# A change to a kernel

A Trainium2 kernel in Tile. Each change is traced through the code before it is run; then its result is given, and at the end why.

## The inputs

From the reference program:

~~~python
D_MODEL = 2048
BATCH = 1
SEQ = 256
DEPTH = 1
PLE_DIM = 256
R_HEADS = 16
R_HEAD = 64
R_WIDTH = R_HEADS * R_HEAD
DECAY_LORA = 64
AAA_LORA = 64
GATE_LORA = 160
R_GN_EPS = 64e-5
RWKV_COLS = 3 * R_WIDTH + DECAY_LORA + AAA_LORA + GATE_LORA
M_HEADS = 8
M_QK = 64
M_V = 128
M_WIDTH = M_HEADS * M_V
CONV_K = 4
CHUNK = 128
M_NORM_EPS = 1e-6
MLSTM_COLS = 2 * M_HEADS * M_QK + 2 * M_WIDTH + 2 * M_HEADS
GATE_COLS = 2 * D_MODEL
IN_COLS = RWKV_COLS + MLSTM_COLS + GATE_COLS
N_GROUPS = 4
EXPERTS_PER_GROUP = 8
N_EXPERTS = N_GROUPS * EXPERTS_PER_GROUP
TOP_K = 2
D_EXPERT = 512
MOE_BLOCK = 128
LN_EPS = 1e-5
ALPHA = (2 * DEPTH) ** 0.25
BETA = (8 * DEPTH) ** -0.25
kernel_name = 'hybrid_rwkv7_mlstm_hmoe_block'
F32 = jnp.float32
~~~

The reference program's inputs, by name, type and shape:

~~~text
x: float32 [1, 256, 2048]
p: float32 [1, 1, 256, 256]
w_in: float32 [1, 2048, 10544]
mu_shift: float32 [1, 3360]
w0: float32 [1, 1024]
w_w2: float32 [1, 64, 1024]
a0: float32 [1, 1024]
w_a2: float32 [1, 64, 1024]
w_g2: float32 [1, 160, 1024]
k_k: float32 [1, 1024]
k_a: float32 [1, 1024]
r_k: float32 [1, 16, 64]
lnx_w: float32 [1, 1024]
lnx_b: float32 [1, 1024]
conv_w: float32 [1, 4, 1024]
conv_b: float32 [1, 1024]
i_bias: float32 [1, 8]
f_bias: float32 [1, 8]
mh_w: float32 [1, 1024]
b_gate: float32 [1, 4096]
w_br: float32 [1, 1024, 2048]
w_bm: float32 [1, 1024, 2048]
w_out: float32 [1, 2048, 2048]
ln1_w: float32 [1, 2048]
ln1_b: float32 [1, 2048]
w_rg: float32 [1, 2048, 4]
b_rg: float32 [1, 4]
w_re: float32 [1, 2048, 32]
b_re: float32 [1, 32]
w_gate: float32 [1, 32, 2048, 512]
w_up: float32 [1, 32, 2048, 512]
w_down: float32 [1, 32, 512, 2048]
w_pg: float32 [1, 2048, 2048]
w_ple: float32 [1, 256, 2048]
ln2_w: float32 [1, 2048]
ln2_b: float32 [1, 2048]
~~~

## The kernel

This version passes the check below. Parts that the changes do not touch are left out, as marked.

~~~python
import math
from contextlib import ExitStack
import numpy as np
import concourse.bass as bass
import concourse.tile as tile
from concourse import mybir
from concourse._compat import with_exitstack
FT = mybir.dt.float32
FR = mybir.dt.float32r
I32 = mybir.dt.int32
AF = mybir.ActivationFunctionType
OP = mybir.AluOpType
AX = mybir.AxisListType
ENG = mybir.EngineType
D = 2048
T = 256
NE = 32
ALPHA = 2.0 ** 0.25
CDEC = math.exp(-0.5)
_VEC = {}
_n = 0
for _name, _w in (("mu_r", 8), ("mu_k", 8), ("mu_v", 8), ("mu_l", 3), ("w0", 8), ("a0", 8), ("k_k", 8),
                  ("k_a", 8), ("r_k", 8), ("lnx_w", 8), ("lnx_b", 8), ("cw0", 8), ("cw1", 8), ("cw2", 8),
                  ("cw3", 8), ("conv_b", 8), ("mh_w", 8), ("b_gate", 32)):
    _VEC[_name] = _n
    _n += _w
NVEC = _n
_CST = {}
_n = 0
for _name, _w in (("ident", 128), ("tris", 128), ("tri", 128), ("blk", 128), ("ones", 128),
                  ("io32", 32), ("eye32", 32), ("eye64", 64), ("nm1", 64), ("nm1t", 64), ("lv", 320)):
    _CST[_name] = _n
    _n += _w
NCST = _n
def _constants():
    c = np.zeros((128, NCST), np.float32)
    p = np.arange(128)[:, None]
    j = np.arange(128)[None, :]
    def put(name, a):
        c[:, _CST[name]:_CST[name] + a.shape[1]] = a
    put("ident", p == j)
    put("tri", p <= j)
    put("tris", p < j)
    put("blk", (p // 64) == (j // 64))
    put("ones", np.ones((128, 128)))
    i = p % 64
    k = np.arange(64)[None, :]
    put("eye64", i == k)
    put("nm1", -1.0 * ((i % 2 == 1) & (k == i - 1)))
    put("nm1t", -1.0 * ((k % 2 == 1) & (i == k - 1)))
    put("lv", np.concatenate([((i // b) % 2 == 1) & (k // b == i // b - 1) for b in (2, 4, 8, 16, 32)], 1))
    put("eye32", p % 32 == np.arange(32)[None, :])
    put("io32", np.broadcast_to(np.arange(32) - 1.0e4, (128, 32)))
    return c
def _selectors():
    s = np.zeros((8, 8, 128), np.float32)
    for h in range(8):
        s[h, h, :] = 1.0
    return s.reshape(8, 1024)
PG_AT = (-1, 0, 1, 4, 5, 8, 9, 12, 13, 16)
NPG = 206
AHEAD = 4
PLE_K = 11
LN2_POOL = (0, 1, 3, 5)
HOOK_GU, HOOK_LN, HOOK_IT = (-10, -5, 0, 5), 10, 15
Y_M1, Y_TG = (0, 1), (0, 1)
Y_PRO = (1, 1, 1, 2, 1, 1, 2, 2, 1, 1, 1, 1, 1, 2, 1, 2)
def _carve(t, off, *dims, p0=0, p1=128):
    n = int(np.prod(dims))
    ap = t[p0:p1, off:off + n]
    if len(dims) > 1:
        names = "abcde"[:len(dims)]
        ap = ap.rearrange("p (%s) -> p %s" % (" ".join(names), " ".join(names)),
                          **{m: d for m, d in zip(names, dims)})
    return ap
@with_exitstack
def hybrid_block(ctx: ExitStack, tc: tile.TileContext, xt, xp, vec, cst, sel8, rows, ln1c, pt, w_lora, w_rkv, w_qk,
                 w_mv, w_o, w_gt, lw, lg1, w_br, w_bm, w_out, ifb, w_rt, b_rt, w_gate, w_up, w_down, w_pg, out,
                 dbg=None):
    nc = tc.nc
    pe, act, dve, pool, sp = nc.tensor, nc.scalar, nc.vector, nc.gpsimd, nc.sync
    mm = pe.matmul
    sb = ctx.enter_context(tc.tile_pool(name="sb", bufs=1))
    ps = ctx.enter_context(tc.tile_pool(name="ps", bufs=1, space=bass.MemoryType.PSUM))
    ctx.enter_context(tc.manual_schedule())
    def dump(name, ap):
        if dbg is not None and name in dbg:
            sp.dma_start(dbg[name], ap)
    def bank2():
        return ps.tile([128, 2, 512], FT, name="dps", tag="d", bufs=2)
    def bank():
        return ps.tile([128, 512], FT, name="mps", tag="m", bufs=4)
    def big(i, dt=FT):
        return sb.tile([128, 4096], dt, name=f"B{i}", tag=f"B{i}")
    B = [big(i, FR if i in (2, 7, 8, 9) else FT) for i in range(12)]
    M = sb.tile([128, 1024], FT, name="M")
    C = sb.tile([128, NCST], FT, name="C")
    V = sb.tile([128, NVEC], FT, name="V")
    V1 = sb.tile([128, 35], FT, name="V1")
    sm = sb.tile([128, 160], FT, name="sm")
    def passing(dt=FT):
        return sb.tile([128, 1280], dt, name="R", tag="R")
    R0 = passing()
    def cst_(name, w=None, o=0):
        return C[:, _CST[name] + o:_CST[name] + o + (w or 128)]
    def v_(name, i):
        return V[:, _VEC[name] + i:_VEC[name] + i + 1]
    ident = cst_("ident")
    bdmask = cst_("tris", 256).bitcast(I32)
    xh = _carve(B[8], 0, 16, 256)
    xl = _carve(B[9], 0, 16, 256)
    wraw = [_carve(B[6], 1024 * i, 2, 512) for i in range(4)]
    wh = [_carve(B[7], 512 * i, 512) for i in range(4)]
    wl = [_carve(B[7], 2048 + 512 * i, 512) for i in range(4)]
    xraw = _carve(B[3], 0, 16, 256)
    eps_r = sm[:, 0:1]
    eps_m = sm[:, 1:2]
    eps_l = sm[:, 2:3]
    one_c = sm[:, 3:4]
    dve.memset(eps_r, 64e-5)
    dve.memset(eps_m, 1e-6)
    dve.memset(eps_l, 1e-5)
    dve.memset(one_c, 1.0)
    lwt = _carve(M, 0, 512)
    lg1t = _carve(M, 512, 256, p1=32)
    zl = _carve(M, 768, 256)
    zg0 = _carve(R0, 0, 256)
    zg1 = _carve(R0, 256, 256, p1=32)
    units = []
    loads, subs, between, at_step = [], [], {}, {}
    state = {"dma": 0, "split": 0, "sub": 0, "ps": None}
    def unit(kind, srcs, nk, ncol, mv, evac):
        u = len(units)
        units.append((kind, nk, ncol, mv, evac))
        for k in range(0, nk, 2):
            loads.append([s[:, k:k + 2, :] for s in srcs])
            subs.extend([(u, k, len(loads) - 1), (u, k + 1, len(loads) - 1)])
    def issue(n):
        while state["dma"] < min(n, len(loads)):
            i = state["dma"]
            o = 0
            for s in loads[i]:
                w = s.shape[-1]
                sp.dma_start(wraw[i % 4][:, :, o:o + w], s)
                o += w
            state["dma"] += 1
            if i in between:
                between[i]()
    def split(n):
        while state["split"] < min(n, len(subs)):
            i = state["split"]
            u, k, d = subs[i]
            ncol = units[u][2]
            src, h = wraw[d % 4][:, k % 2, :ncol], wh[i % 4][:, :ncol]
            act.activation(h, src, AF.Copy)
            dve.tensor_tensor(wl[i % 4][:, :ncol], src, h.bitcast(FT), op=OP.subtract)
            if k % 2 == 1:
                issue(d + 5)
            state["split"] += 1
    mixers, evacs = [], []
    clock = {"wait": 0}
    def empty(n=1, every=False):
        while n and evacs:
            try:
                next(evacs[0])
                n -= 1
            except StopIteration:
                evacs.pop(0)
        assert n or not evacs or not every
# ... lines 170 to 185 left out
    def drain():
        empty(100, True)
        while mixers:
            try:
                next(mixers[0])
            except StopIteration:
                mixers.pop(0)
    def run(hi):
        i = state["sub"]
        while i < len(subs) and subs[i][0] < hi:
            u, k, _ = subs[i]
            kind, nk, ncol, mv, evac = units[u]
            mh, ml = mv[0] if len(mv) == 1 else mv
            if i in at_step:
                at_step[i]()
            split(i + AHEAD)
            if k == 0:
                state["ps"] = bank2()
            pt_ = state["ps"]
            h, l = wh[i % 4], wl[i % 4]
            while mh is yrh and free["y"] < k // 2:
                advance()
            first, last = k == 0, k == nk - 1
            if kind == "T":
                n = ncol // 128
                for c in range(n):
                    o = pt_[:, c // 2, (c % 2) * 256:(c % 2) * 256 + 256]
                    cs_ = slice(c * 128, c * 128 + 128)
                    mm(o, h[:, cs_], mh[:, k, :], start=first and c % 2 == 0, stop=False)
                    mm(o, h[:, cs_], ml[:, k, :], start=False, stop=False)
                    mm(o, l[:, cs_], mh[:, k, :], start=False, stop=last and (c % 2 == 1 or c == n - 1))
            else:
                for tb in range(2):
                    o = pt_[:, tb, :]
                    ts_ = slice(tb * 128, tb * 128 + 128)
                    mm(o, mh[:, k, ts_], h, start=first, stop=False)
                    mm(o, ml[:, k, ts_], h, start=False, stop=False)
                    mm(o, mh[:, k, ts_], l, start=False, stop=last)
            if last:
                empty(100, True)
                evacs.append(evac(pt_))
            advance()
            i += 1
# ... lines 229 to 240 left out
    Q = _carve(F1, 1548, 2, 256)
    Kp = _carve(F1, 2060, 2, 256)
    PR = _carve(K1, 0, 2, 2, 2, 128)
# ... lines 244 to 247 left out
    QK = _carve(K1, 3072, 2, 256)
# ... lines 249 to 252 left out
    BA = _carve(K2, 0, 2, 4, 4, 128)
    TG = _carve(K0, 0, 2, 4, 2, 64)
# ... lines 255 to 262 left out
    free = {"zr": -1, "zv": -1, "Q": -1, "o": -1, "y": -1}
    def shift_mix(dst, src, mu, omu):
        act.activation(dst, src, AF.Identity, bias=0.0, scale=omu)
        dve.scalar_tensor_tensor(dst[:, 1:], src[:, :255], mu, dst[:, 1:], op0=OP.mult, op1=OP.add)
    def chunk_of(p_, c):
        return p_[:, c // 2, (c % 2) * 256:(c % 2) * 256 + 256]
    def vm(name, i):
        return v_(name, i), V1[:, _VEC[name] + i:_VEC[name] + i + 1]
    def evac_lora(p_):
        mu, omu = vm("mu_l", 0)
        shift_mix(zl, chunk_of(p_, 0), mu, omu)
        mu, omu = vm("mu_l", 1)
        shift_mix(zg0, chunk_of(p_, 1), mu, omu)
        mu, omu = vm("mu_l", 2)
        shift_mix(zg1, chunk_of(p_, 2)[:32], mu[:32], omu[:32])
        act.activation(igfg, chunk_of(p_, 2), AF.Copy)
        yield
        act.activation(zl[:64], zl[:64], AF.Tanh)
        act.activation(zg0, zg0, AF.Sigmoid)
        act.activation(zg1, zg1, AF.Sigmoid)
    def evac_rk(g):
        def f(p_):
            while free["zr"] < g - 1:
                yield
            for c in range(2):
                shift_mix(zr[:, c], chunk_of(p_, c), *vm("mu_r", 2 * g + c))
                yield
                shift_mix(zk[:, c], chunk_of(p_, 2 + c), *vm("mu_k", 2 * g + c))
                yield
            if g:
                mixers.append(rwkv(g))
        return f
    def evac_v(g):
        def f(p_):
            while free["zv"] < g - 1:
                yield
            for c in range(4):
                shift_mix(zv[:, c // 2, c % 2], chunk_of(p_, c), *vm("mu_v", 2 * g + c))
                yield
            if g == 0:
                mixers.append(rwkv(0))
        return f
    def pairs(out_, lhsT, rhs):
        for i in range(2):
            r = slice(64 * i, 64 * i + 64)
            mm(out_[r], lhsT[r], rhs[r], start=True, stop=True)
    def rwkv(g):
# ... lines 310 to 315 left out
        for c in range(2):
            o = slice(c * 256, c * 256 + 256)
            w = slice(c * 128, c * 128 + 128)
            w2 = slice(256 + c * 128, 384 + c * 128)
            mm(pw[:, o], lwt[:64, w], zl[:64], start=True, stop=True)
            mm(pa[:, o], lwt[64:, w], zl[64:], start=True, stop=True)
            mm(pg[:, o], lwt[:, w2], zg0, start=True, stop=False)
            mm(pg[:, o], lg1t[:, w], zg1, start=False, stop=True)
        for c in range(2):
            act.activation(cs[:, 2 * c:2 * c + 2, 1:], pw[:, c * 256:c * 256 + 256].rearrange(
# ... lines 326 to 380 left out
        for tb in range(2):
# ... lines 382 to 395 left out
        for tb in range(2):
            for c in range(2):
                for q in range(2):
                    pB = bank()
                    n = slice(64 * q, 64 * q + 64)
                    t = slice(tb * 128, tb * 128 + 128)
                    rhs = PR[n, c, tb].rearrange("p w t -> p (w t)")
                    mm(pB[:, :256], Kp[n, c, t], rhs, start=True, stop=True)
# ... lines 404 to 409 left out
        for h in range(8):
            tb, c, q = h // 4, (h // 2) % 2, h % 2
            n = slice(64 * q, 64 * q + 64)
            for i in range(2):
                r = slice(64 * i, 64 * i + 64)
                mm(pA[q][r, (h // 2) * 64:(h // 2) * 64 + 64], PR[n, c, tb, 0, r],
                   Q[n, c, tb * 128 + 64 * i:tb * 128 + 64 * i + 64], start=True, stop=True)
# ... lines 417 to 424 left out
        for i in range(2):
            r = slice(64 * i, 64 * i + 64)
            aef = BA[r, :, :, 2, r].rearrange("p s h n -> p (s h) n")
            dve.tensor_tensor(tgf[r, :, 1, :], aef, bc8(cst_("nm1t", 64)[r]), op=OP.mult)
        dve.tensor_tensor(tgf[:, :, 1, :], tgf[:, :, 1, :], bc8(cst_("eye64", 64)), op=OP.add)
        yield 2
        for lv in range(5):
            ml_ = cst_("lv", 64, lv * 64)[:, None, :].to_broadcast([128, 4, 64])
            for tb in range(2):
                pm = bank()
                for h in range(4):
                    for i in range(2):
                        r = slice(64 * i, 64 * i + 64)
                        mm(pm[r, h * 64:h * 64 + 64], BA[r, tb, h, 2, r], TG[r, tb, h, 0, :], start=True, stop=True)
                dve.tensor_tensor(M1[:, tb], pm[:, :256].rearrange("p (h n) -> p h n", h=4), ml_, op=OP.mult)
                yield Y_M1[tb]
            for tb in range(2):
                pt_ = bank()
                for h in range(4):
                    o = h * 128
                    pairs(pt_[:, o:o + 64], TG[:, tb, h, 1, :], M1[:, tb, h, :])
                    pairs(pt_[:, o + 64:o + 128], M1[:, tb, h, :], TG[:, tb, h, 1, :])
                tg = TG[:, tb].rearrange("p h w n -> p (h w n)")
                dve.tensor_tensor(tg, tg, pt_, op=OP.subtract)
                yield Y_TG[tb]
        lo, up = slice(0, 64), slice(64, 128)
        pm = bank()
        for tb in range(2):
# ... lines 453 to 460 left out
        for tb in range(2):
# ... lines 462 to 477 left out
        for c in range(2):
            for q in range(2):
                h = 2 * c + q
                o = pS[64 * q:64 * q + 64, c * 64:c * 64 + 64]
                mm(o, QK[:, 0, h * 64:h * 64 + 64], nS[:, 0, h, :], start=True, stop=False)
                mm(o, QK[:, 1, h * 64:h * 64 + 64], vN[:, 0, h * 64:h * 64 + 64], start=False, stop=True)
        for c in range(2):
            act.activation(S0[:, c], pS[:, c * 64:c * 64 + 64], AF.Copy, scale=scal[:, c:c + 1])
        pY = bank()
        for h in range(4):
            o = pY[:, h * 64:h * 64 + 64]
            mm(o, BA[:, 0, h, 1, :], vN[:, 0, h * 64:h * 64 + 64], start=True, stop=False)
            mm(o, BA[:, 0, h, 3, :], nS[:, 0, h, :], start=False, stop=True)
        norm([pY[:, :256].rearrange("p (h n) -> p h n", h=4)], 0)
        yield 2
        px = (bank(), bank())
        for c in range(2):
            for q in range(2):
                h, n = 2 * c + q, slice(64 * q, 64 * q + 64)
                o = px[q][:, c * 64:c * 64 + 64]
                mm(o, BA[:, 1, h, 0, :], vN[:, 1, h * 64:h * 64 + 64], start=True, stop=False)
                mm(o, PR[n, c, 1, 0, :], S0[n, c, :], start=False, stop=True)
        for q in range(2):
            act.activation(Xs[:, 1, q::2, :], px[q][:, :128].rearrange("p (c n) -> p c n", c=2), AF.Copy)
# ... lines 502 to 508 left out
        for c in range(2):
            for q in range(2):
                h, n = 2 * c + q, slice(64 * q, 64 * q + 64)
                o = pY[q][:, c * 64:c * 64 + 64]
                mm(o, BA[:, 1, h, 1, :], vN[:, 1, h * 64:h * 64 + 64], start=True, stop=False)
                mm(o, BA[:, 1, h, 3, :], nS[:, 1, h, :], start=False, stop=False)
                mm(o, PR[n, c, 1, 1, :], S0[n, c, :], start=False, stop=True)
        norm([pY[q][:, :128].rearrange("p (c n) -> p c n", c=2) for q in range(2)], 1)
        yield 3
        py = bank()
# ... lines 519 to 533 left out
    def norm(ys, tb):
        n = len(ys)
        for q, y in enumerate(ys):
            m = mean[:, tb, q::n]
            dve.tensor_reduce(m, y, axis=AX.X, op=OP.add)
            dve.tensor_scalar(m, m, -1.0 / 64, None, op0=OP.mult)
            dve.tensor_tensor(yN[:, tb, q::n], y, m[:, :, None].to_broadcast([128, 4 // n, 64]), op=OP.add)
        act.activation(ysq[:, tb], yN[:, tb], AF.Square)
        dve.tensor_reduce(rstd[:, tb], ysq[:, tb], axis=AX.X, op=OP.add)
        act.activation(rstd[:, tb], rstd[:, tb], AF.Sqrt, scale=1.0 / 64, bias=eps_r)
        dve.reciprocal(rstd[:, tb], rstd[:, tb])
        dve.tensor_tensor(yN[:, tb], yN[:, tb], rstd[:, tb, :, None].to_broadcast([128, 4, 64]), op=OP.mult)
# ... lines 546 to 571 left out
    def evac_qk(w):
        dst = (qT, kT)[w]
        def f(p_):
            while free["zr"] < 3:
                yield
            for c in range(4):
                src, d, i = chunk_of(p_, c), dst[:, c], 4 * w + c
                act.activation(d, src, AF.Identity, scale=v_("cw3", i), bias=v_("conv_b", i))
                for j in range(1, 4):
                    dve.scalar_tensor_tensor(d[:, j:], src[:, :256 - j], v_("cw%d" % (3 - j), i), d[:, j:],
                                             op0=OP.mult, op1=OP.add)
                yield
            act.activation(sgq, dst, AF.Sigmoid)
            dve.scalar_tensor_tensor(dst, dst, 1.0 if w == 0 else 0.125, sgq, op0=OP.mult, op1=OP.mult)
        return f
    def evac_mv(w):
        def f(p_):
            while free["Q"] < 3:
                yield
            for tb in range(2):
                act.activation(vm_[:, tb, 4 * w:4 * w + 4, :128], p_[:, tb].rearrange("p (h n) -> p h n", h=4),
                               AF.Copy)
                yield
            if w == 0:
                pool.memset(vm_[:, :, :, 128:129], 1.0)
            else:
                mixers.append(mlstm())
        return f
    def evac_o(w):
        def f(p_):
            for b in range(2):
                act.activation(so[:, 4 * w + 2 * b:4 * w + 2 * b + 2].rearrange("p c t -> p (c t)"), p_[:, b],
                               AF.Sigmoid)
                yield
            free["o"] = w
        return f
    def mlstm():
        y8 = big(3, FR)
        ymh, yml = _carve(y8, 0, 8, 256), _carve(y8, 2048, 8, 256)
        ym.append((ymh, yml))
# ... lines 612 to 614 left out
        for tb in range(2):
            pe.transpose(pc[:, tb * 128:tb * 128 + 128], igfg[:, tb * 128:tb * 128 + 128], ident)
        for tb in range(2):
# ... lines 618 to 632 left out
        mm(pa[:, :8], cst_("tri"), lt1[:, 0], start=True, stop=True)
        mm(pa[:, 8:16], cst_("ones"), lt1[:, 0], start=True, stop=False)
        mm(pa[:, 8:16], cst_("tri"), lt1[:, 1], start=False, stop=True)
        dve.tensor_copy(acol.rearrange("p s h -> p (s h)"), pa[:, :16])
        dve.tensor_tensor(gcol, lif[:, :, 0, :], acol, op=OP.subtract)
        yield 1
        pg = bank()
        for tb in range(2):
# ... lines 641 to 645 left out
        for tb in range(2):
# ... lines 647 to 652 left out
        held = {}
        def scores(h):
            c, n = h // 2, slice(64 * (h % 2), 64 * (h % 2) + 64)
            e = ew[h % 2]
            p0, p1 = held[h] = bank(), bank()
# ... lines 658 to 668 left out
        def values(h):
            e = ew[h % 2]
            pn = held.pop(h)[1][:, 128:386]
            mm(pn[:, :129], e[:, :128], vm_[:, 0, h, :], start=True, stop=True)
            mm(pn[:, 129:], e[:, 128:256], vm_[:, 0, h, :], start=True, stop=False)
            mm(pn[:, 129:], e[:, 256:], vm_[:, 1, h, :], start=False, stop=True)
            pn2 = pn.rearrange("p (s n) -> p s n", s=2)
            dve.tensor_scalar(den[:, :, None], pn2[:, :, 128:129], -1.0, None, op0=OP.mult)
# ... lines 677 to 681 left out
        def spread(h):
            for tb in range(2):
                dve.bn_stats(hst, hN[:, tb, h, :])
                dve.bn_aggr(hmv[:, tb, h], hst)
        for h in range(10):
# ... lines 687 to 725 left out
    def evac_gate(u):
        def f(p_):
            for c in range(4):
                i = 4 * u + c
                act.activation(gates[i // 16][:, i % 16], chunk_of(p_, c), AF.Sigmoid, bias=v_("b_gate", i))
                yield
        return f
    fl = lambda a: a.rearrange("p c t -> p (c t)")
    ym, mix, xa = [], [], []
    def evac_br(u):
        def f(p_):
            for b in range(2):
                gt = fl(gates[0][:, 4 * u + 2 * b:4 * u + 2 * b + 2])
                dve.tensor_tensor(gt, gt, p_[:, b], op=OP.mult)
                yield
        return f
    def evac_bm(u):
        def f(p_):
            if u == 0:
                mix.extend(_carve(big(i, FR), 0, 16, 256) for i in (4, 5))
            for b in range(2):
                i = 4 * u + 2 * b
                gr, gm = fl(gates[0][:, i:i + 2]), fl(gates[1][:, i:i + 2])
                dve.tensor_tensor(gm, gm, p_[:, b], op=OP.mult)
                dve.tensor_tensor(gr, gr, gm, op=OP.add)
                hi = fl(mix[0][:, i:i + 2])
                act.activation(hi, gr, AF.Copy)
                dve.tensor_tensor(fl(mix[1][:, i:i + 2]), gr, hi.bitcast(FT), op=OP.subtract)
                yield
        return f
    stats = _carve(sm, 16, 2, 4, 6)
    def evac_out(u):
        def f(p_):
            x1, xres = xa
            for tb in range(2):
                o = slice(512 * u, 512 * u + 512)
                dve.scalar_tensor_tensor(x1[:, tb, o], xres[:, tb, o], ALPHA, p_[:, tb], op0=OP.mult,
                                         op1=OP.add)
                dve.bn_stats(stats[:, tb, u], x1[:, tb, o])
                yield
        return f
    wg_ = [None] * 12
    def place(i):
        if wg_[i] is None:
            wg_[i] = big(i)
        return wg_[i]
    def expert(e):
        return 8 * (e % 4) + e // 4
    QS = (2, 1, 0, 3)
    gus = [(e, q) for e in range(NE) for q in QS]
    gu_free = [0, 1, 2, 3]
    gu_at, gu_place = {}, {}
    def load_gu(n=8):
        while n and gu_free and len(gu_at) < len(gus):
            n -= 1
            e, q = gus[len(gu_at)]
            gu_place[e, q] = gu_free.pop(0)
            w = gu_at[e, q] = place(gu_place[e, q])
            for j, src in enumerate((w_gate, w_up)):
                s = src[expert(e)].rearrange("(p k) f -> p (k f)", k=16)
                sp.dma_start(w[:, j * 2048:j * 2048 + 2048], s[:, q * 2048:q * 2048 + 2048])
    ring = []
    for e in range(NE):
        ring += [("pg", PG_AT.index(e - 1), 0)] if e - 1 in PG_AT else []
        ring += [("dn", e, 0), ("dn", e, 1)]
    loaded = [0]
    def item(*key):
        return place((10, 5, 6, 7)[ring.index(key) % 4])
    def load_items(n):
        for kind, e, q in ring[loaded[0]:loaded[0] + n]:
            w = item(kind, e, q)
            if kind == "dn":
                s = w_down[expert(e)].rearrange("(c p) n -> p c n", p=128)
                sp.dma_start(w.rearrange("p (c n) -> p c n", c=2), s[:, 2 * q:2 * q + 2])
            else:
                sp.dma_start(w[:, :18 * NPG], w_pg[e])
        loaded[0] += n
    lnr = _carve(B[11], 0, 2, 2048)
    lnc = _carve(sm, 128, 2, 16)
    def load_lnr():
        sp.dma_start(sm[:, 128:160], ln1c)
        for i in range(2):
            sp.dma_start(lnr[:, i], rows[i:i + 1, :].to_broadcast([128, 2048]))
    xm = (xh, xl)
    def u_rk(g):
        unit("T", [w_rkv[0, g], w_rkv[1, g]], 16, 512, xm, evac_rk(g))
    def u_v(g):
        unit("T", [w_rkv[2, g], w_rkv[2, g + 1]], 16, 512, xm, evac_v(g))
    def u_gt(*us):
        for u in us:
            unit("T", [w_gt[u]], 16, 512, xm, evac_gate(u))
# ... lines 817 to 857 left out
    def vec_ready():
        pool.memset(Gf.rearrange("p a b c -> p (a b c)"), 0.0)
        dve.tensor_scalar(V1[:, :27], V[:, :27], -1.0, 1.0, op0=OP.mult, op1=OP.add)
        dve.tensor_scalar(V1[:, 27:], V[:, _VEC["k_a"]:_VEC["k_a"] + 8], -1.0, 1.0, op0=OP.mult, op1=OP.add)
    def part_x(q):
        s = slice(4 * q, 4 * q + 4)
        act.activation(xh[:, s], xraw[:, s], AF.Copy)
        dve.tensor_tensor(xl[:, s], xraw[:, s], xh[:, s].bitcast(FT), op=OP.subtract)
# ... lines 866 to 872 left out
    drain()
    rw = passing()
    wrt = _carve(rw, 0, 16, 36)
    brt = _carve(rw, 576, 36)
# ... lines 877 to 881 left out
    x1 = _carve(big(8), 0, 2, 2048)
    acc = _carve(big(9), 0, 2, 2048)
    xa.extend((x1, acc))
    for tb in range(2):
        sp.dma_start(acc[:, tb], xp[tb * 128:tb * 128 + 128, :])
    run(len(units))
    empty(100, True)
# ... lines 889 to 891 left out
    for tb in range(2):
        dve.bn_aggr(mv[:, tb], stats[:, tb])
        act.activation(mv[:, tb, 1:2], mv[:, tb, 1:2], AF.Sqrt, bias=eps_l)
        dve.reciprocal(mv[:, tb, 1:2], mv[:, tb, 1:2])
# ... lines 896 to 899 left out
    for q in range(4):
        o = slice(512 * q, 512 * q + 512)
        act.activation(x1[:, 0, o], x1[:, 0, o], AF.Identity, scale=mv[:, 0, 1:2], bias=nmu)
        dve.tensor_scalar(x1[:, 1, o], x1[:, 1, o], mv[:, 1, 0:1], mv[:, 1, 1:2], op0=OP.subtract, op1=OP.mult)
    def logits(k):
        j = k % 4
        for i in range(2):
            mm(plt[32 * j:32 * j + 32, 256 * i:256 * i + 256], wrt[:, k, 4 * i:4 * i + 32], x1T[:, k, :],
               start=k < 4 and i == 0, stop=k >= 12 and i == 1)
    for q in range(4):
        for half in range(2):
            pt_ = bank()
            for j in range(2):
                k = 4 * q + 2 * half + j
                for tb in range(2):
                    pe.transpose(pt_[:, j * 256 + tb * 128:j * 256 + tb * 128 + 128],
                                 x1[:, tb, k * 128:k * 128 + 128], ident)
            for j in range(2):
                k = 4 * q + 2 * half + j
                src, w, b = pt_[:, j * 256:j * 256 + 256], lnc[:, 0, k:k + 1], lnc[:, 1, k:k + 1]
                if j:
                    dve.tensor_scalar(x1T[:, k], src, w, b, op0=OP.mult, op1=OP.add)
                else:
                    act.activation(x1T[:, k], src, AF.Identity, scale=w, bias=b)
        o = slice(512 * q, 512 * q + 512)
        for tb in range(2):
            eng = (pool, dve)[tb]
# ... lines 927 to 936 left out
    for tb in range(2):
# ... lines 938 to 940 left out
    for tb in range(2):
        act.activation(acc[:, tb].rearrange("t (p k) -> t k p", k=16),
                       x1[:, tb].rearrange("t (k p) -> t k p", k=16), AF.Copy, scale=ALPHA)
    def ple(u):
        n = min(NPG, D - NPG * u)
        o = slice(NPG * u, NPG * u + n)
        w, wp = (_carve(item("pg", u, 0), *a) for a in ((0, 16, NPG), (16 * NPG, 2, NPG)))
        pp, pq = bank2(), bank2()
        def products(k0, k1):
            for k in range(k0, k1):
                for tb in range(2):
                    mm(pp[:, tb, :n], x1T[:, k, tb * 128:tb * 128 + 128], w[:, k, :n], start=k == 0, stop=k == 15)
        def finish():
            products(PLE_K, 16)
            for tb in range(2):
                for k in range(2):
                    mm(pq[:, tb, :n], ptT[:, k, tb * 128:tb * 128 + 128], wp[:, k, :n], start=k == 0, stop=k == 1)
            load_items(1)
            sg = _carve(passing(), 0, 2, NPG)[:, :, :n]
            act.activation(sg, pp[:, :, :n], AF.Sigmoid)
            dve.tensor_tensor(sg, sg, pq[:, :, :n], op=OP.mult)
            dve.tensor_tensor(acc[:, :, o], acc[:, :, o], sg, op=OP.add)
        products(0, PLE_K)
        return finish
# ... lines 965 to 967 left out
    def rt(*dims):
        n = int(np.prod(dims))
        a = _carve(M, ro[0], *dims)
        ro[0] += n
        return a
# ... lines 973 to 975 left out
    def first_max(src, n, top, sel_):
        tmp = rt(2, n)
        t1 = rt(2, 1)
        dve.tensor_reduce(top, src, axis=AX.X, op=OP.max)
        dve.tensor_tensor(tmp, src, top.to_broadcast([128, 2, n]), op=OP.is_equal)
        dve.tensor_tensor(tmp, tmp, cst_("io32", n)[:, None, :].to_broadcast([128, 2, n]), op=OP.mult)
        dve.tensor_reduce(t1, tmp, axis=AX.X, op=OP.min)
        dve.tensor_tensor(sel_, tmp, t1.to_broadcast([128, 2, n]), op=OP.is_equal)
# ... lines 984 to 997 left out
    wts, rnk = (sb.tile([128, 2, 4, 8], FT, name=n) for n in ("wts", "rnk"))
    dve.tensor_tensor(msel, tall(sel12), wide(gsel), op=OP.mult)
    prk = bank()
    fe = lambda a, tb: a[:, tb].rearrange("p g e -> p (g e)")
    mm(prk[:, :32], cst_("tris"), fe(msel, 0), start=True, stop=True)
    mm(prk[:, 32:64], cst_("ones"), fe(msel, 0), start=True, stop=False)
    mm(prk[:, 32:64], cst_("tris"), fe(msel, 1), start=False, stop=True)
    mm(prk[:, 64:96], cst_("ones"), fe(msel, 0), start=True, stop=False)
    mm(prk[:, 64:96], cst_("ones"), fe(msel, 1), start=False, stop=True)
    eg, gw = rt(2, 4), rt(2, 1)
    dve.tensor_tensor(eg, lgt[:, :, :4], gmx.to_broadcast([128, 2, 4]), op=OP.subtract)
    act.activation(eg, eg, AF.Exp)
    ee, w1, w2 = rt(2, 1), rt(2, 1), rt(2, 1)
    dve.tensor_tensor(ee, m2, m1, op=OP.subtract)
    act.activation(ee, ee, AF.Exp)
    dve.scalar_tensor_tensor(rnk.rearrange("p s g e -> p (s g e)"), msel.rearrange("p s g e -> p (s g e)"), -1.0e4,
                             prk[:, :64], op0=OP.mult, op1=OP.add)
    cnt = sb.tile([1, 32], I32, name="cnt")
    dve.tensor_copy(cnt, prk[0:1, 64:96])
    def expert_weights():
        dve.tensor_reduce(gw, eg, axis=AX.X, op=OP.add)
        dve.reciprocal(gw, gw)
        dve.tensor_scalar(w1, ee, 1.0, None, op0=OP.add)
        dve.reciprocal(w1, w1)
        dve.tensor_tensor(w1, w1, gw, op=OP.mult)
        dve.tensor_tensor(w2, w1, ee, op=OP.mult)
        dve.tensor_tensor(s1, s1, w1.to_broadcast([128, 2, 8]), op=OP.mult)
        dve.tensor_tensor(s2, s2, w2.to_broadcast([128, 2, 8]), op=OP.mult)
        dve.tensor_tensor(wt12, s1, s2, op=OP.add)
        dve.tensor_tensor(wts, tall(wt12), wide(gsel), op=OP.mult)
    xg = _carve(B[11], 0, 16, 128)
    yq = _carve(B[11], 2048, 2048)
    OH = _carve(M, 0, 2, 128)
    hb = _carve(M, 768, 128)
    OHo = _carve(M, 896, 2, 32)
    rsh = sm[:, 12:14]
    wsl = sm[:, 14:15]
    xgo = [_carve(C, _CST[n], 16, 32) for n in ("eye64", "tris")]
    hbo = [_carve(sm, 32, 128), _carve(V, 0, 128)]
    def gather(oh, dst, n):
        for k0 in range(0, 16, 4):
            pf = bank().rearrange("p (k s) -> p k s", k=4)[:, :, :n]
            for k in range(4):
                kc = k0 + k
                for tb in range(2):
                    mm(pf[:, k, :], x1[:, tb, kc * 128:kc * 128 + 128], oh[:, tb, :], start=tb == 0, stop=tb == 1)
            act.activation(dst[:, k0:k0 + 4, :], pf, AF.Copy)
    def hot_quad(e0):
        dve.tensor_tensor(OH.rearrange("p s (e n) -> p s e n", e=4),
                          rnk[:, :, :, e0 // 4, None].to_broadcast([128, 2, 4, 32]),
                          cst_("io32", 32)[:, None, None, :].to_broadcast([128, 2, 4, 32]), op=OP.is_equal)
    def gather_quad(e0, lo=0):
        gather(OH[:, :, lo:], xg[:, :, lo:], 128 - lo)
        dve.tensor_tensor(OH.rearrange("p s (e n) -> p s e n", e=4), OH.rearrange("p s (e n) -> p s e n", e=4),
                          wts[:, :, :, e0 // 4, None].to_broadcast([128, 2, 4, 32]), op=OP.mult)
    def up_part(e, q, xs, pu):
        w = _carve(gu_at[e, q], 0, 2, 4, 512)
        for k in range(4):
            for j in range(4):
                mm(pu[32 * j:32 * j + 32].rearrange("p (a f) -> p a f", a=2), xs[:, 4 * q + k, :],
                   w[:, :, k, 128 * j:128 * j + 128], start=q == QS[0] and k == 0,
                   stop=q == QS[-1] and k == 3)
    def glu(pu, dst):
        act.activation(dst, pu[:, :128], AF.Sigmoid)
        dve.tensor_tensor(dst, dst, pu[:, :128], op=OP.mult)
        dve.tensor_tensor(dst, dst, pu[:, 128:256], op=OP.mult)
    def turn_h(h):
        ph = bank()
        pe.transpose(ph[:, :128], h, ident)
        act.activation(h, ph[:, :128], AF.Copy)
        return h
    def down(e, hT_, pd=None, cs=range(4)):
        pd = bank() if pd is None else pd
        for c in cs:
            w = _carve(item("dn", e, c // 2), 0, 2, 2048)
            for j in range(4):
                mm(pd[32 * j:32 * j + 32, :], hT_[:, 32 * c:32 * c + 32], w[:, c % 2, 512 * j:512 * j + 512],
                   start=c == 0, stop=c == 3)
        return pd
    def weights(sw, swt):
        pw = bank()
        for tb in range(2):
            pe.transpose(pw[:, tb * 128:tb * 128 + 128], sw[:, tb, :], ident)
        act.activation(swt, pw[:, :256], AF.Copy)
        return pw
    def scatter(n=128):
        SWT = _carve(passing(), 0, 256)
        weights(OH, SWT)
        yield
        for j in range(4):
            o = slice(512 * j, 512 * j + 512)
            for tb in range(2):
                pt_ = bank()
                mm(pt_, SWT[:n, tb * 128:tb * 128 + 128], yq[:n, o], start=True, stop=True)
                dve.tensor_tensor(acc[:, tb, o], acc[:, tb, o], pt_, op=OP.add)
    def hot(dst, e, base, n):
        dve.tensor_scalar(rsh, rnk[:, :, e % 4, e // 4], float(-base), None, op0=OP.add)
        for tb in range(2):
            dve.tensor_scalar(dst[:, tb, :].rearrange("p (j n) -> p j n", j=n),
                              cst_("io32", 32)[:, None, :].to_broadcast([128, n, 32]), rsh[:, tb:tb + 1], None,
                              op0=OP.is_equal)
    def pick(oh):
        yo = _carve(passing(), 0, 512)
        pz = bank()
        for tb in range(2):
            for j in range(4):
                mm(pz[32 * j:32 * j + 32, :], oh[:, tb, :], x1[:, tb, 512 * j:512 * j + 512], start=tb == 0,
                   stop=tb == 1)
        act.activation(yo, pz, AF.Copy)
        return yo
    def turn(yo, dst):
        pz = bank()
        for i in range(4):
            pe.transpose(pz[:, 128 * i:128 * i + 128], yo[:, 128 * i:128 * i + 128], ident)
        act.activation(dst.rearrange("p (j i) s -> p i j s", i=4),
                       pz.rearrange("p (i j s) -> p i j s", i=4, s=32), AF.Copy)
    def gather_over(e, base, dst):
        hot(OHo, e, base, 1)
        turn(pick(OHo), dst)
    def weights_over(e, base, r):
        oh = _carve(r, 512, 2, 128)
        hot(oh, e, base, 4)
        oh = oh.bitcast(FT)
        pw = weights(oh, _carve(r, 1024, 256))
        for tb in range(2):
            mm(pw[:, 256:257], oh[:, tb, :], wts[:, tb, e % 4, e // 4:e // 4 + 1], start=tb == 0, stop=tb == 1)
        dve.tensor_copy(wsl, pw[:, 256:257])
    def scatter_over(pd, r, zs):
        yh, yl, oht = _carve(r, 0, 512), _carve(r, 512, 512), _carve(r, 1024, 256)
        act.activation(yh, pd, AF.Copy, scale=wsl)
        dve.scalar_tensor_tensor(yl, pd, wsl, yh.bitcast(FT), op0=OP.mult, op1=OP.subtract)
        for tb in range(2):
            pz = [bank() if z is None else z for z in zs[4 * tb:4 * tb + 4]]
            for y in (yh, yl):
                for j, z in enumerate(pz):
                    q = slice(32 * j, 32 * j + 32)
                    mm(z, oht[q, tb * 128:tb * 128 + 128], y[q], start=y is yh, stop=y is yl)
            for j, z in enumerate(pz):
                o = slice(512 * j, 512 * j + 512)
                dve.tensor_tensor(acc[:, tb, o], acc[:, tb, o], z, op=OP.add)
    def block_over(e, base, h):
        r = passing(FR)
        pd = down(e, turn_h(h))
        weights_over(e, base, r)
        scatter_over(pd, r, [None] * 8)
    def rest(e, c0, base):
        if base < T:
            with tc.If(c0 > base):
                gather_over(e, base, xgo[0])
                pu = bank()
                for q in QS:
                    up_part(e, q, xgo[0], pu[:, :256])
                glu(pu, hbo[0])
                block_over(e, base, hbo[0])
                rest(e, c0, base + 32)
    def count(e):
        return nc.values_load(cnt[0:1, expert(e):expert(e) + 1], min_val=0, max_val=256,
                              skip_runtime_bounds_check_because="a count of 256 tokens")
    hot_quad(0)
    ple_rest()
    turn(pick(OH[:, :, :32]), xg[:, :, :32])
    expert_weights()
    c0 = count(0)
    with tc.If(c0 > 32):
        gather_over(0, 32, xgo[0])
        with tc.If(c0 > 64):
            gather_over(0, 64, xgo[1])
    for e in range(NE):
        i = e % 4
        with tc.If(c0 > 96):
            rest(e, c0, 96)
            gather_over(e, 32, xgo[0])
            gather_over(e, 64, xgo[1])
        if e < NE - 1:
            hot(OHo, e + 1, 32, 1)
        pu, pu2 = bank2(), bank2()
        pus = [pu[:, 0, :256], pu[:, 1, :256], pu2[:, 0, :256]]
        for q in QS:
            up_part(e, q, xg[:, :, 32 * i:32 * i + 32], pus[0])
            with tc.If(c0 > 32):
                up_part(e, q, xgo[0], pus[1])
                with tc.If(c0 > 64):
                    up_part(e, q, xgo[1], pus[2])
            gu_free.append(gu_place[e, q])
            load_gu()
        if e == NE - 2:
            load_items(2)
            ln2 = _carve(place(gu_free.pop()), 0, 2, 2048)
            for r in range(2):
                sp.dma_start(ln2[:, r], rows[2 + r:3 + r, :].to_broadcast([128, 2048]))
        glu(pus[0], hb)
        if e == 0:
            gather_quad(0, 32)
        if e == NE - 1:
            list(scatter(96))
            down(e, turn_h(hb), pu2[:, 1], (0, 1))
        with tc.If(c0 > 32):
            glu(pus[1], hbo[0])
            with tc.If(c0 > 64):
                glu(pus[2], hbo[1])
        if e < NE - 1:
            c1 = count(e + 1)
            with tc.If(c1 > 32):
                turn(pick(OHo), xgo[0])
                with tc.If(c1 > 64):
                    gather_over(e + 1, 64, xgo[1])
        if e == NE - 1:
            with tc.If(c0 > 64):
                block_over(e, 64, hbo[1])
            break
        pd = down(e, turn_h(hb))
        for j in range(4):
            src, dst = pd[32 * j:32 * j + 32, :], yq[32 * i:32 * i + 32, 512 * j:512 * j + 512]
            act.activation(dst, src, AF.Copy)
        r = passing(FR)
        with tc.If(c0 > 32):
            turn_h(hbo[0])
            weights_over(e, 32, r)
            with tc.If(c0 > 64):
                down(e, turn_h(hbo[1]), pu[:, 0])
            down(e, hbo[0], pu2[:, 1])
        if e != NE - 3:
            load_items(2)
        with tc.If(c0 > 32):
            scatter_over(pu2[:, 1], r, [pu[:, 1], pu2[:, 0], None, None, None, None, pu2[:, 1], pu[:, 1]])
            with tc.If(c0 > 64):
                weights_over(e, 64, r)
                scatter_over(pu[:, 0], r, [None] * 8)
        c0 = c1
        if i == 3:
            sc = scatter()
            next(sc)
            hot_quad(e + 1)
            gather_quad(e + 1)
            list(sc)
        if e in PG_AT:
            ple(PG_AT.index(e))()
            if e == PG_AT[-1]:
                gu_free.append(4)
                load_gu()
    with tc.If(c0 > 32):
        block_over(e, 32, hbo[0])
    r = passing(FR)
    weights_over(e, 0, r)
    act.activation(sm[:, 15:16], one_c, AF.Sqrt)
    zs = [pu[:, 0], pu[:, 1], pu2[:, 0]] + [bank() for _ in range(4)] + [pu2[:, 1]]
    def take(i):
        mm(zs[i], ident, acc[:, i // 4, 512 * (i % 4):512 * (i % 4) + 512], start=True, stop=False)
    for i in range(7):
        take(i)
    down(e, hb, pu2[:, 1], (2, 3))
    yh, yl, oht = _carve(r, 0, 512), _carve(r, 512, 512), _carve(r, 1024, 256)
    act.activation(yh, pu2[:, 1], AF.Copy, scale=wsl)
    dve.scalar_tensor_tensor(yl, pu2[:, 1], wsl, yh.bitcast(FT), op0=OP.mult, op1=OP.subtract)
    for tb in range(2):
        if tb:
            take(7)
        for y in (yh, yl):
            for j in range(4):
                q = slice(32 * j, 32 * j + 32)
                mm(zs[4 * tb + j], oht[q, tb * 128:tb * 128 + 128], y[q], start=False, stop=y is yl)
        for j in range(4):
            dve.bn_stats(stats[:, tb, j], zs[4 * tb + j])
        dve.bn_aggr(mv[:, tb], stats[:, tb])
        act.activation(mv[:, tb, 1:2], mv[:, tb, 1:2], AF.Sqrt, bias=eps_l)
        dve.reciprocal(mv[:, tb, 1:2], mv[:, tb, 1:2])
    for i in range(8):
        tb, o = i // 4, slice(512 * (i % 4), 512 * (i % 4) + 512)
        xq = acc[:, tb, o]
        dve.scalar_tensor_tensor(xq, zs[i], mv[:, tb, 0:1], ln2[:, 0, o], op0=OP.subtract, op1=OP.mult)
        if i in LN2_POOL:
            act.activation(xq, xq, AF.Copy, scale=mv[:, tb, 1:2])
            pool.tensor_tensor(xq, xq, ln2[:, 1, o], op=OP.add)
        else:
            dve.scalar_tensor_tensor(xq, xq, mv[:, tb, 1:2], ln2[:, 1, o], op0=OP.mult, op1=OP.add)
        if i % 2:
            o = slice(512 * (i % 4) - 512, 512 * (i % 4) + 512)
            sp.dma_start(out[tb * 128:tb * 128 + 128, o], acc[:, tb, o])
def _layout(i):
    f = lambda n: np.asarray(i[n])[0]
    A = np.ascontiguousarray
    perm = (16 * np.arange(128)[None, :] + np.arange(16)[:, None]).reshape(-1)
    kp = lambda w, n: A(w.reshape(n, 128, w.shape[1]).transpose(1, 0, 2))
    tiles = lambda w, c: A(np.stack([kp(w[:, o:o + c], w.shape[0] // 128) for o in range(0, w.shape[1], c)]))
    x, p, w_in = np.asarray(i["x"])[0], f("p"), f("w_in")
    a = {}
    a["xt"] = kp(x.T, 16)
    a["xp"] = A(x[:, perm])
    cols = {"mu_l": np.zeros(384, np.float32)}
    mu = f("mu_shift")
    cols["mu_r"], cols["mu_k"], cols["mu_v"] = mu[:1024], mu[1024:2048], mu[2048:3072]
    cols["mu_l"][:288] = mu[3072:]
    for n in ("w0", "a0", "k_k", "k_a", "lnx_w", "lnx_b", "conv_b", "mh_w", "b_gate"):
        cols[n] = f(n)
    cols["r_k"] = f("r_k").reshape(-1)
    for j in range(4):
        cols["cw%d" % j] = f("conv_w")[j]
    vec = np.zeros((128, NVEC), np.float32)
    for n, v in cols.items():
        vec[:, _VEC[n]:_VEC[n] + v.size // 128] = v.reshape(-1, 128).T
    a["vec"] = vec
    a["cst"] = _constants()
    a["sel8"] = _selectors()
    a["ln1c"] = A(np.concatenate([f("ln1_w").reshape(128, 16), f("ln1_b").reshape(128, 16)], 1))
    a["rows"] = A(np.stack([f("ln1_w")[perm], f("ln1_b")[perm], f("ln2_w"), f("ln2_b")]))
    a["pt"] = kp(p.T, 2)
    lora = np.zeros((D, 384), np.float32)
    lora[:, :288] = w_in[:, 3072:3360]
    lora[:, 288:296] = w_in[:, 5408:5416]
    lora[:, 320:328] = w_in[:, 5416:5424]
    a["w_lora"] = kp(lora, 16)
    a["w_rkv"] = A(tiles(w_in[:, :3072], 256).reshape(3, 4, 128, 16, 256))
    a["w_qk"] = tiles(w_in[:, 3360:4384], 512)
    a["w_mv"] = tiles(w_in[:, 4384:5408], 512)
    a["w_o"] = tiles(w_in[:, 5424:6448], 512)
    a["w_gt"] = tiles(w_in[:, 6448:], 512)
    low = np.concatenate([np.concatenate([f("w_w2"), f("w_a2")], 0).reshape(128, 4, 256),
                          f("w_g2")[:128].reshape(128, 4, 256)], 2)
    a["lw"] = A(low.transpose(1, 0, 2))
    a["lg1"] = A(f("w_g2")[128:].reshape(32, 4, 256).transpose(1, 0, 2))
    a["w_br"] = tiles(f("w_br"), 512)
    a["w_bm"] = tiles(f("w_bm"), 512)
    a["w_out"] = tiles(f("w_out")[:, perm], 512)
    a["ifb"] = A(np.concatenate([f("i_bias"), f("f_bias")])[None])
    a["w_rt"] = A(np.concatenate([f("w_rg"), f("w_re")], 1).reshape(128, 16, 36))
    a["b_rt"] = A(np.concatenate([f("b_rg"), f("b_re")])[None])
    for n in ("w_gate", "w_up", "w_down"):
        a[n] = A(f(n))
    n = -(-D // NPG)
    wpg, wpl = np.zeros((128, 16, n * NPG), np.float32), np.zeros((128, 2, n * NPG), np.float32)
    wpg[:, :, :D], wpl[:, :, :D] = f("w_pg").reshape(128, 16, D), kp(f("w_ple"), 2)
    cut = lambda w, m: w.reshape(128, m, n, NPG).transpose(2, 0, 1, 3).reshape(n, 128, m * NPG)
    a["w_pg"] = A(np.concatenate([cut(wpg, 16), cut(wpl, 2)], 2))
    return a
_INS = ["xt", "xp", "vec", "cst", "sel8", "rows", "ln1c", "pt", "w_lora", "w_rkv", "w_qk", "w_mv", "w_o", "w_gt", "lw",
        "lg1", "w_br", "w_bm", "w_out", "ifb", "w_rt", "b_rt", "w_gate", "w_up", "w_down", "w_pg"]
_OUTS = [((256, 2048), "float32")]
def kernel(**inputs):
    import numpy as _np
    import concourse.bacc as _bacc
    import concourse.tile as _tile
    from concourse import mybir as _mybir
    from concourse.bass_utils import run_bass_kernel_spmd as _run
    nc = _bacc.Bacc("TRN2", target_bir_lowering=False, num_devices=1)
    laid = _layout(inputs)
    arrays, args = {}, []
    for name in _INS:
        a = laid[name]
        arrays[f"in_{name}_dram"] = a
        args.append(nc.dram_tensor(f"in_{name}_dram", a.shape, _mybir.dt.from_np(a.dtype), kind="ExternalInput").ap())
    for i, (shape, dtype) in enumerate(_OUTS):
        dt = _mybir.dt.from_np(_np.dtype(dtype))
        args.append(nc.dram_tensor(f"out_{i}_dram", shape, dt, kind="ExternalOutput").ap())
# ... lines 1351 to 1356 left out
~~~

## The check

Each version is built for the chip and then run in the instruction-level simulator with its race detector on. The run must end, and the outputs must be finite and agree with the reference within bounds. A version can fail by a data race, a semaphore race, a deadlock, NaN or inf, wrong values, a read of memory that it has not written, or a refusal by the build. The simulator fills memory that was never written with NaN and refuses most reads of bytes that still belong to an earlier tile. Tile gives a tile its slot at its first write; tiles of one tag take their slots in the order in which the code first writes them, while other ready work may be reordered; a deadlock over slots is found when the kernel is built.

## Change 1, to the kernel above

~~~diff
--- before.py
+++ after.py
@@ -61,6 +61,7 @@
 NPG = 206
 AHEAD = 4
 PLE_K = 11
+NTAKE = 4
 LN2_POOL = (0, 1, 3, 5)
 HOOK_GU, HOOK_LN, HOOK_IT = (-10, -5, 0, 5), 10, 15
 Y_M1, Y_TG = (0, 1), (0, 1)
@@ -1085,11 +1086,10 @@
         weights(OH, SWT)
         yield
         for j in range(4):
-            o = slice(512 * j, 512 * j + 512)
+            pt_, o = bank2(), slice(512 * j, 512 * j + 512)
             for tb in range(2):
-                pt_ = bank()
-                mm(pt_, SWT[:n, tb * 128:tb * 128 + 128], yq[:n, o], start=True, stop=True)
-                dve.tensor_tensor(acc[:, tb, o], acc[:, tb, o], pt_, op=OP.add)
+                mm(pt_[:, tb, :], SWT[:n, tb * 128:tb * 128 + 128], yq[:n, o], start=True, stop=True)
+            dve.tensor_tensor(acc[:, :, o], acc[:, :, o], pt_, op=OP.add)
     def hot(dst, e, base, n):
         dve.tensor_scalar(rsh, rnk[:, :, e % 4, e // 4], float(-base), None, op0=OP.add)
         for tb in range(2):
@@ -1168,6 +1168,8 @@
             rest(e, c0, 96)
             gather_over(e, 32, xgo[0])
             gather_over(e, 64, xgo[1])
+        if e == NE - 2:
+            list(scatter(64))
         if e < NE - 1:
             hot(OHo, e + 1, 32, 1)
         pu, pu2 = bank2(), bank2()
@@ -1189,7 +1191,6 @@
         if e == 0:
             gather_quad(0, 32)
         if e == NE - 1:
-            list(scatter(96))
             down(e, turn_h(hb), pu2[:, 1], (0, 1))
         with tc.If(c0 > 32):
             glu(pus[1], hbo[0])
@@ -1206,7 +1207,11 @@
                 block_over(e, 64, hbo[1])
             break
         pd = down(e, turn_h(hb))
-        for j in range(4):
+        if e == NE - 2:
+            r = passing(FR)
+            weights_over(e, 0, r)
+            scatter_over(pd, r, [None] * 8)
+        for j in range(4 if e < NE - 2 else 0):
             src, dst = pd[32 * j:32 * j + 32, :], yq[32 * i:32 * i + 32, 512 * j:512 * j + 512]
             act.activation(dst, src, AF.Copy)
         r = passing(FR)
@@ -1243,21 +1248,25 @@
     zs = [pu[:, 0], pu[:, 1], pu2[:, 0]] + [bank() for _ in range(4)] + [pu2[:, 1]]
     def take(i):
         mm(zs[i], ident, acc[:, i // 4, 512 * (i % 4):512 * (i % 4) + 512], start=True, stop=False)
-    for i in range(7):
+    for i in range(NTAKE):
         take(i)
     down(e, hb, pu2[:, 1], (2, 3))
     yh, yl, oht = _carve(r, 0, 512), _carve(r, 512, 512), _carve(r, 1024, 256)
     act.activation(yh, pu2[:, 1], AF.Copy, scale=wsl)
     dve.scalar_tensor_tensor(yl, pu2[:, 1], wsl, yh.bitcast(FT), op0=OP.mult, op1=OP.subtract)
     for tb in range(2):
-        if tb:
-            take(7)
         for y in (yh, yl):
             for j in range(4):
                 q = slice(32 * j, 32 * j + 32)
-                mm(zs[4 * tb + j], oht[q, tb * 128:tb * 128 + 128], y[q], start=False, stop=y is yl)
+                mm(zs[4 * tb + j], oht[q, tb * 128:tb * 128 + 128], y[q], start=y is yh and 4 * tb + j >= NTAKE,
+                   stop=y is yl)
         for j in range(4):
-            dve.bn_stats(stats[:, tb, j], zs[4 * tb + j])
+            i = 4 * tb + j
+            if i >= NTAKE:
+                xq = acc[:, tb, 512 * j:512 * j + 512]
+                dve.tensor_tensor(xq, xq, zs[i], op=OP.add)
+                zs[i] = xq
+            dve.bn_stats(stats[:, tb, j], zs[i])
         dve.bn_aggr(mv[:, tb], stats[:, tb])
         act.activation(mv[:, tb, 1:2], mv[:, tb, 1:2], AF.Sqrt, bias=eps_l)
         dve.reciprocal(mv[:, tb, 1:2], mv[:, tb, 1:2])
~~~

### Trace

1. The diff in its order.
 - `NTAKE = 4`: a new constant, used in the tail.
 - `scatter`: one `bank2()` (tag "d", 2 slots of 2 banks) per `j` replaces two `bank()` tiles, and one [128,2,512] add replaces two adds.
 - Loop head: `list(scatter(64))` at e = 30. It touches OH, R, yq rows 0–63, acc and tags "m" and "d".
 - e = 31: `list(scatter(96))` is removed.
 - e = 30: after `down`, new `r = passing(FR)`, `weights_over(e, 0, r)` and `scatter_over(pd, r, [None] * 8)`; the yq copies run only for e < 30.
 - Tail: `take` for i = 0..3 only. zs[4..7] start with the yh matmul, then a DVE add into acc, and `bn_stats` reads acc.

2. Shapes and legality of the new scatter. `pt_` is [128,2,512] fp32, so `pt_[:, tb, :]` is one 2 KiB bank and each matmul fills its own bank with start and stop both true. With n = 128, K is 128; with n = 64, `SWT[:64, ...]` and `yq[:64, o]` both start at partition 0 with K = 64. The add reads acc[:, :, o] ([128,2,512], row step 2048) and one PSUM operand. The Trainium skill's PSUM page allows a VectorE instruction one PSUM tensor input, and here there is exactly one. The DVE read of two banks has the same form as `pq[:, :, :n]` in `ple`. No operand is illegal.

3. Does the new use of tag "d" evict a live pu or pu2? Calls at e = 3, 7, ..., 27: `list(sc)` comes after the last reads of pu and pu2, which are in `glu`, in `down(e, hbo[0], pu2[:, 1])` and in the `scatter_over` blocks. Four tiles pass through two slots: j = 0 takes the slot of pu, j = 1 that of pu2, and j = 2 waits for the j = 0 add. Each add follows its two matmuls and needs nothing later, so no cycle forms. The next expert takes fresh tiles. At e = 30 the call stands before `pu, pu2 = bank2(), bank2()`, and e = 29's pair is finished. At e = 31, where pu and pu2 live on into the tail, no scatter runs. No live tile is displaced.

4. Does scatter(64) find its data? For e = 28 and 29, i = 0 and 1, and `range(4 if e < NE - 2 else 0)` still gives 4 trips, so yq rows 0–31 and 32–63 hold the results. OH was made by `hot_quad(28)` at e = 27 and weighted in `gather_quad(28)`; nothing rewrites it later. `weights(OH, SWT)` transposes all 128 slots, and only rows 0–63 are used. Rows 64–95 would be stale, but they are not read. Experts 28 and 29 are each counted once.

5. Expert 30, base block. hb is produced by `glu(pus[0], hb)` and turned in place, and `pd` holds four 32-row strips of output. `weights_over(30, 0, r)`: `hot` gives rsh = rnk[:, :, 2, 7] − 0, and expert(30) = 8·2 + 7 = 23 is the matching group and index. rnk for a chosen token is rank − 10000 and io32 is n − 10000, so equality selects ranks 0–31. `hot` with n = 4 repeats the mask in four strips, so after the transpose partition 32j + s carries slot s. wsl receives the weight per slot. The strips of y and of `oht[q, ...]` match. The result is the weighted contribution of expert 30 once, in place of yq rows 64–95. Nothing is dropped or doubled.

6. R and "m" inside that block. r's parts are 0–511 yh, 512–767 oh then 512–1023 yl, and 1024–1279 oht. oh is last read by the wsl matmuls, and yl is written after `wsl` is copied, with the overlap in one tracked tile. For "m": `pd` first, pw next, then four pz. The third and fourth pz reuse slots whose tiles (pd and pw, or older ones) have their last reads already issued: yh, yl and the wsl copy precede the first pz matmul. tb = 1 waits for the four adds of tb = 0. The row tile at partitions 32j writes only z_j, so two row tiles never share a bank. No wait points forward.

7. Does the second `r = passing(FR)` at e = 30 spoil the first? Its first write is inside `tc.If(c0 > 32)`, after the first r's matmuls were issued; the slot is released by those reads. wsl and rsh are rewritten there, after their reads for base 0. hbo[0], at sm columns 32–159, touches neither column 14 nor columns 12–13. The `up_part` operands were consumed earlier, and OHo is untouched by the new scatter. If c0 ≤ 32 the second r is never written, and nothing outside the two `tc.If(c0 > 32)` blocks reads it. This closes.

8. Removed scatter(96) at e = 31. What rode on it? It brought the adds of experts 28 to 30 into acc before `take`. Those adds now occur at e = 30, earlier than any `take`. `down(e, turn_h(hb), pu2[:, 1], (0, 1))` opens its accumulation in pu2's second bank; pus[2] lies in pu2's first bank, so `first_mm` clears nothing of it. `block_over(31, 64, ...)` and `block_over(31, 32, ...)` use tag "m" only. The group stays open and intact until c = 2, 3.

9. Tail slots. zs = pu0, pu1, pu2_0, four "m" tiles, pu2_1. `take(0..3)` writes pu0, pu1, pu2_0 and the first "m" tile. zs[4..6] are first written at tb = 1, in code order, and no other `bank()` tile is written in between. Four "m" tiles fit four slots, since pw's last read is the wsl copy. None of the first writes is out of order.

10. Tail start flags. tb = 0: i = 0..3, `4 * tb + j >= NTAKE` is false, so yh and yl add onto acc placed by identity. tb = 1: i = 4..7, yh starts, which clears the bank and overwrites all 512 columns, and yl stops. For i = 7 the bank is pu2_1, where expert 31's output lived; yh and yl have been read from it by ACT and DVE, and the same-tile write must wait for those reads. zs[2] in pu2's other bank is read by DVE meanwhile, a different bank. The flags give complete sums.

11. Tail DVE. acc there still holds the value that `take` would have loaded, and only i < 4 were taken. `zs[i] = xq` makes `bn_stats` read 512 SBUF values just written, with Tile's dependency between them. In the last loop the same slice is in0 and out of `scalar_tensor_tensor`, at identical addresses, with ln2 at the same start partition. zs[0..3] remain PSUM. The local `i` is reassigned by the later `for i in range(8)`, and `take` is not called again. The values match the old form up to fp32 rounding.

12. Forecast. The omitted interiors (`rwkv`, `mlstm`, `run`, `advance`) belong to phases before these lines and are not altered. The riskiest new access is the tb = 1 start into zs[7] = pu2[:, 1], closed by the earlier `act.activation(yh, pu2[:, 1], ...)` and the yl instruction on the same tile. Next comes tag "d" in `scatter`, closed by its placement before pu's allocation at e = 30. No fault was found, so a pass is expected.

Verdict before the run: it passes the check (chance of passing: 91 in 100).

### Result

The version passed the check.

## Why change 1 passed

A near version deadlocked:

~~~text
DeadlockException: Deadlock detected!
Tile mps_48195 (needed by I-48192, BassTileConditionalBlock from kernel.py::1222) is waiting for a slot of tag 'm' of pool 'ps' (bufs=4); only 1 of that tag's slots is held (by mps_48124), but this control-flow block can't start until as many are free as its body uses.
If the tiles on a line above must be live at the same time, raise bufs= for their tag or give some of them another tag.
  line 1359, in kernel: with _tile.TileContext(nc) as tc:
~~~

From that version to this one:

~~~diff
--- before.py
+++ after.py
@@ -1208,4 +1208,8 @@
             break
         pd = down(e, turn_h(hb))
+        if e == NE - 2:
+            r = passing(FR)
+            weights_over(e, 0, r)
+            scatter_over(pd, r, [None] * 8)
         for j in range(4 if e < NE - 2 else 0):
             src, dst = pd[32 * j:32 * j + 32, :], yq[32 * i:32 * i + 32, 512 * j:512 * j + 512]
@@ -1225,7 +1229,4 @@
                 weights_over(e, 64, r)
                 scatter_over(pu[:, 0], r, [None] * 8)
-        if e == NE - 2:
-            weights_over(e, 0, r)
-            scatter_over(pd, r, [None] * 8)
         c0 = c1
         if i == 3:
~~~

The place that could most easily break is the tag "m" slot of `pd` at e = 30. That tag has four slots (`bufs=4`). `pd = down(e, turn_h(hb))` takes one, and `scatter_over(pd, r, [None] * 8)` reads it last, in the yh and yl instructions.

In this version those reads stand directly after `down`, before the two later `with tc.If(c0 > 32)` blocks, so `pd` is free when either block must start.

The near version put the same calls after the second block. Counting from its hunk header, line 1222 is the `tc.If(c0 > 32)` around `scatter_over(pu2[:, 1], r, [pu[:, 1], pu2[:, 0], None, None, ...])`. Inside it the nested `scatter_over(pu[:, 0], r, [None] * 8)` asks for four `bank()` tiles at a time. The message says one slot is held, by mps_48124 (`pd` by the code: no other "m" tile written before the block is read after it), and that the block cannot start until as many are free as its body uses. Three free slots do not meet a need for four, and the reader of `pd` stood behind the block.

The rule comes from the message. Outside a block, the third `pz` can simply wait for the slot of `pd`, which its earlier reads release.

On a chip. No chip run of this version is shown, and a pass in the simulator leaves that open.

The trace in hindsight. The forecast was right. Steps 5 and 6 hold: the base block of expert 30 is correct, and inside it `pd` is read before the third `pz` needs a slot.

No step's conclusion is found false. One detail of step 3 is wrong: it lists `down(e, hbo[0], pu2[:, 1])` among the reads of pu2, but that call writes pu2, and `scatter_over` reads it afterwards, still before `list(sc)`.

One gap remains. Step 6 ends with "No wait points forward" and step 7 follows only SBUF data (r, wsl, rsh, hbo[0], OHo) into the later Ifs. Neither asks whether an "m" tile is still held when a block needing four slots starts. Step 12 calls the start into zs[7] the riskiest access; the near run points to `pd` instead.

The pass settles the slot doubts of steps 3, 6 and 9 for the build, and the sums of steps 10 and 11 for the check. Step 12 sets aside left-out lines that the change does not alter.

To carry over. When a PSUM tile's last read is moved relative to a `tc.If`, count the tag's slots still held where the block starts against those its body uses, nested blocks included. Under `tc.manual_schedule()`, as in this kernel, a held tile whose reader stands after the block cannot be released first.
